# A change to a kernel

A Trainium2 kernel in Tile. Each change is traced through the code before it is run; then its result is given, and at the end why.

## The inputs

From the reference program:

~~~python
D_MODEL = 2048
BATCH = 1
SEQ = 256
DEPTH = 1
MIX_WIDTH = D_MODEL
ATTN_WIDTH = MIX_WIDTH // 2
SSM_WIDTH = MIX_WIDTH - ATTN_WIDTH
HEAD_DIM = 64
N_Q_HEADS = ATTN_WIDTH // HEAD_DIM
KV_RATIO = 8
N_KV_HEADS = N_Q_HEADS // KV_RATIO
KV_DIM = N_KV_HEADS * HEAD_DIM
WINDOW = 128
SSM_GROUP = 16
N_SSM_GROUPS = SSM_WIDTH // SSM_GROUP
STATE = 64
IN_COLS = ATTN_WIDTH + 2 * KV_DIM + SSM_WIDTH
D_FF = ((8 * D_MODEL // 3 + 255) // 256) * 256
CONV_WIDTH = 3
EPS = 1e-6
NEG = -1e30
kernel_name = "hybrid_swa_s5_convffn_sandwich_adaln"
_drawn_inputs = setup_inputs
def setup_inputs(seed: int = 0) -> dict:
    key = jax.random.key(seed)
    ks = jax.random.split(key, 32)
    nrm = jax.random.normal
    G, P, H = N_SSM_GROUPS, STATE, SSM_GROUP
    return {
        "x": nrm(ks[0], (BATCH, SEQ, D_MODEL), jnp.float32),
        "c": nrm(ks[1], (BATCH, D_MODEL), jnp.float32),
        "w_ada": nrm(ks[2], (DEPTH, D_MODEL, 6 * D_MODEL), jnp.float32) * (0.5 * D_MODEL ** -0.5),
        "b_ada": nrm(ks[3], (DEPTH, 6 * D_MODEL), jnp.float32) * 0.02,
        "g_pre_mix": 1.0 + 0.1 * nrm(ks[4], (DEPTH, D_MODEL), jnp.float32),
        "g_post_mix": 1.0 + 0.1 * nrm(ks[5], (DEPTH, D_MODEL), jnp.float32),
        "w_in": nrm(ks[6], (DEPTH, D_MODEL, IN_COLS), jnp.float32) * D_MODEL ** -0.5,
        "attn_sinks": nrm(ks[7], (DEPTH, N_Q_HEADS), jnp.float32),
        "lam_re": -0.5 + 0.01 * nrm(ks[8], (DEPTH, G, P), jnp.float32),
        "lam_im": jnp.pi * jnp.arange(P, dtype=jnp.float32)[None, None, :]
                  + 0.01 * nrm(ks[9], (DEPTH, G, P), jnp.float32),
        "log_step": jax.random.uniform(ks[10], (DEPTH, G), jnp.float32,
                                       minval=math.log(1e-3), maxval=math.log(1e-1)),
        "ssm_b_re": nrm(ks[11], (DEPTH, G, P, H), jnp.float32) * (2 * H) ** -0.5,
        "ssm_b_im": nrm(ks[12], (DEPTH, G, P, H), jnp.float32) * (2 * H) ** -0.5,
        "ssm_c_re": nrm(ks[13], (DEPTH, G, H, P), jnp.float32) * 0.5,
        "ssm_c_im": nrm(ks[14], (DEPTH, G, H, P), jnp.float32) * 0.5,
        "ssm_d": nrm(ks[15], (DEPTH, G, H), jnp.float32),
        "w_glu": nrm(ks[16], (DEPTH, SSM_WIDTH, SSM_WIDTH), jnp.float32) * SSM_WIDTH ** -0.5,
        "g_attn_out": 1.0 + 0.1 * nrm(ks[17], (DEPTH, ATTN_WIDTH), jnp.float32),
        "g_ssm_out": 1.0 + 0.1 * nrm(ks[18], (DEPTH, SSM_WIDTH), jnp.float32),
        "w_out": nrm(ks[19], (DEPTH, MIX_WIDTH, D_MODEL), jnp.float32) * MIX_WIDTH ** -0.5,
        "g_pre_ffn": 1.0 + 0.1 * nrm(ks[20], (DEPTH, D_MODEL), jnp.float32),
        "g_post_ffn": 1.0 + 0.1 * nrm(ks[21], (DEPTH, D_MODEL), jnp.float32),
        "w_up": nrm(ks[22], (DEPTH, D_MODEL, 2 * D_FF), jnp.float32) * D_MODEL ** -0.5,
        "conv_w": nrm(ks[23], (DEPTH, CONV_WIDTH, 2 * D_FF), jnp.float32) * CONV_WIDTH ** -0.5,
        "conv_b": nrm(ks[24], (DEPTH, 2 * D_FF), jnp.float32) * 0.01,
        "w_down": nrm(ks[25], (DEPTH, D_FF, D_MODEL), jnp.float32) * D_FF ** -0.5,
    }
def setup_inputs(seed=0):
    import zlib
    import numpy as np
    out = dict(_drawn_inputs(seed))
    spreads = {}
    factors = {'attn_sinks': 3.227, 'lam_re': 8.0, 'conv_b': 7.389}
    for name, (base, spread) in spreads.items():
        noise = np.random.default_rng([zlib.crc32(name.encode()), seed]).standard_normal(out[name].shape)
        drawn = base * np.exp(spread * noise) if base else spread * noise
        out[name] = __import__('jax').numpy.asarray(drawn.astype(out[name].dtype))
    for name, factor in factors.items():
        out[name] = (out[name] * factor).astype(out[name].dtype)
    return out
~~~

## The kernel

This version passes the check below.

~~~python
import math
from contextlib import ExitStack
import concourse.bass as bass
import concourse.tile as tile
from concourse import mybir
from concourse._compat import with_exitstack
F32 = mybir.dt.float32
F32R = mybir.dt.float32r
AF = mybir.ActivationFunctionType
ALU = mybir.AluOpType
AX = mybir.AxisListType
PSUM = bass.MemoryType.PSUM
DRAM = bass.MemoryType.DRAM
P = 128
D = 2048
KD = D // P
S = 256
FF = 5632
KF = FF // P
HD = 64
T = 8
NC = S // T
NQ = 32
SH = 16
EPS = 1e-6
NEG = -1e30
MAGIC = 12582912.0
TWO_PI = 2.0 * math.pi
TP1 = 6.28125
TP2 = 0.0019350051879882812
TP3 = TWO_PI - TP1 - TP2
SH_M, SC_M, GT_M, SH_F, SC_F, GT_F = range(6)
C1 = {}
_off = 0
for _n, _w in (("cT", 16), ("ident", 128), ("bT", 96), ("g_pre_mix", 16), ("g_pre_ffn", 16), ("g_post_ffn", 16),
               ("g_attn", 8), ("g_ssm", 8), ("sinks", 16), ("lam_re", 32), ("lam_im", 32), ("log_step", 32)):
    C1[_n] = (_off, _w)
    _off += _w
C1W = _off
def dap(ap, offset, dims):
    return bass.AP(tensor=ap.tensor, offset=ap.offset + offset, ap=[list(d) for d in dims])
@with_exitstack
def decoder_layer(ctx: ExitStack, tc: tile.TileContext, i, out, dbg=None, upto=99):
    nc = tc.nc
    ctx.enter_context(tc.manual_schedule(engines={mybir.EngineType.SP}))
    V, A, G, PE = nc.vector, nc.scalar, nc.gpsimd, nc.tensor
    const = ctx.enter_context(tc.tile_pool(name="const", bufs=1, reuse_waits="tile"))
    rawp = ctx.enter_context(tc.tile_pool(name="rawp", bufs=5, reuse_waits="tile"))
    keep = ctx.enter_context(tc.tile_pool(name="keep", bufs=1, reuse_waits="tile"))
    dram = ctx.enter_context(tc.tile_pool(name="dram", bufs=1, space=DRAM))
    psum = ctx.enter_context(tc.tile_pool(name="psum", bufs=1, space=PSUM))
    def bank(b, name):
        return psum.tile([P, 512], F32, tag=f"b{b}", name=name)
    cnt = [0]
    def raw(src, cols, name, q=None):
        cnt[0] += 1
        t = rawp.tile([P, 2048], F32, tag="raw", name=f"{name}_{cnt[0]}")
        (q or nc.sync).dma_start(t[:, :cols], src)
        return t
    def show(name, ap):
        if dbg is not None and name in dbg:
            nc.sync.dma_start(dbg[name], ap)
    c1 = const.tile([P, C1W], F32, name="c1")
    nc.sync.dma_start(c1, i["consts"])
    def col(name):
        o_, w_ = C1[name]
        return c1[:, o_:o_ + w_]
    ident = col("ident")
    x1 = keep.tile([P, 2, D], F32, tag="x", name="x1")
    nc.sync.dma_start(x1, i["x"])
    stat = const.tile([P, 64], F32, name="stat")
    neg_half = const.tile([P, 2], F32, name="neg_half")
    V.memset(neg_half, -0.5)
    ones = const.tile([P, P], F32, name="ones")
    V.memset(ones, 1.0)
    e_col = const.tile([P, NQ], F32, name="e_col")
    V.memset(e_col, math.e)
    csil = const.tile([P, KD], F32, name="csil")
    A.activation(csil, col("cT"), AF.Exp, scale=-1.0)
    V.tensor_scalar_add(csil, csil, 1.0)
    V.reciprocal(csil, csil)
    V.tensor_mul(csil, csil, col("cT"))
    cbc = keep.tile([P, D], F32, tag="cbc", name="cbc")
    def bcast_rows(src_cols, dst, b0):
        for n4 in range(4):
            ps = bank(b0 + n4 % 2, "ps_bc")
            for j in range(4):
                k = 4 * n4 + j
                PE.matmul(ps[:, j * P:(j + 1) * P], lhsT=src_cols[:, k:k + 1].to_broadcast([P, P]), rhs=ident,
                          start=True, stop=True)
            A.copy(dst[:, n4 * 512:(n4 + 1) * 512], ps)
    bcast_rows(csil, cbc, 6)
    ada = const.tile([P, 6 * KD], F32, name="ada")
    def ada_granule(vec, m):
        t = raw(i["w_ada"][vec, m], 2048, f"ada{vec}")
        V.tensor_tensor_reduce(t, t, cbc, 1.0, 0.0, ALU.mult, ALU.add,
                               accum_out=ada[:, vec * KD + m:vec * KD + m + 1])
    def acol(vec, m):
        return ada[:, vec * KD + m:vec * KD + m + 1]
    bp1 = const.tile([P, 6 * KD], F32, name="bp1")
    V.tensor_scalar_add(bp1, col("bT"), 1.0)
    shift = const.tile([P, 2, KD], F32, name="shift")
    scale = const.tile([P, 2, KD], F32, name="scale")
    def scale_col(which, vec, g, m):
        V.tensor_scalar(scale[:, which, m:m + 1], acol(vec, m), bp1[:, vec * KD + m:vec * KD + m + 1],
                        col(g)[:, m:m + 1], ALU.add, ALU.mult)
    def shift_col(which, vec, m):
        V.tensor_add(shift[:, which, m:m + 1], acol(vec, m), col("bT")[:, vec * KD + m:vec * KD + m + 1])
    def rstd_of(dst, sums, width, n):
        V.tensor_scalar(dst, sums, 1.0 / n, EPS, ALU.mult, ALU.add)
        G.tensor_tensor(dst, dst, neg_half[:, :width], ALU.pow)
    def act_affine(dst, src, s_, b_, *ops):
        A.activation(dst, src, AF.Identity, scale=s_, bias=b_)
    act = ctx.enter_context(tc.tile_pool(name="act", bufs=1, reuse_waits="tile"))
    s1 = ExitStack()
    p1 = s1.enter_context(tc.tile_pool(name="p1", bufs=1, reuse_waits="tile"))
    p2 = s1.enter_context(tc.tile_pool(name="p2", bufs=1, reuse_waits="tile"))
    hT = [act.tile([P, 8, S], F32, tag=f"A{j}", name=f"hT{j}") for j in range(2)]
    xn = p1.tile([P, 2, D], F32, tag="Z0", name="xn")
    for tt in range(2):
        A.activation(xn[:, tt], x1[:, tt], AF.Square, accum_out=stat[:, tt:tt + 1])
    rstd_of(stat[:, 2:4], stat[:, 0:2], 2, D)
    for tt in range(2):
        A.activation(xn[:, tt], x1[:, tt], AF.Copy, scale=stat[:, 2 + tt:3 + tt])
    for k in range(0, KD, 2):
        ps = bank(6 + (k // 2) % 2, "ps_xt")
        for kk in range(2):
            for tt in range(2):
                PE.transpose(ps[:, kk * S + tt * P:kk * S + (tt + 1) * P], xn[:, tt, (k + kk) * P:(k + kk + 1) * P], ident)
        A.copy(hT[k // 8][:, k % 8:k % 8 + 2].rearrange("p a b -> p (a b)"), ps)
    t1 = p1.tile([P, 4096], F32, tag="Z1", name="t1")
    t1o = [0]
    def tmp1(*dims):
        n = math.prod(dims)
        t = t1[:, t1o[0]:t1o[0] + n]
        t1o[0] += n
        if len(dims) > 1:
            names = "abcd"[:len(dims)]
            t = t.rearrange(f"p ({' '.join(names)}) -> p {' '.join(names)}", **dict(zip(names, dims)))
        return t
    b_in = tmp1(2, NQ, SH)
    G.dma_start(b_in, i["ssm_b"])
    b_re, b_im = b_in[:, 0], b_in[:, 1]
    lr, li = col("lam_re"), col("lam_im")
    dt, mag, ang, nn, rr, ab, sn, cs = (tmp1(NQ) for _ in range(8))
    G.tensor_tensor(dt, e_col, col("log_step"), ALU.pow)
    V.tensor_mul(mag, lr, dt)
    G.tensor_tensor(mag, e_col, mag, ALU.pow)
    V.tensor_mul(ang, li, dt)
    V.tensor_scalar(nn, ang, 1.0 / TWO_PI, MAGIC, ALU.mult, ALU.add)
    V.tensor_scalar_add(nn, nn, -MAGIC)
    V.scalar_tensor_tensor(rr, nn, -TP1, ang, ALU.mult, ALU.add)
    V.scalar_tensor_tensor(rr, nn, -TP2, rr, ALU.mult, ALU.add)
    V.scalar_tensor_tensor(rr, nn, -TP3, rr, ALU.mult, ALU.add)
    V.tensor_scalar(rr, rr, 3.1415925, -3.1415925, ALU.min, ALU.max)
    V.scalar_tensor_tensor(ab, rr, -1.0, rr, ALU.mult, ALU.max)
    half_pi = const.tile([P, 1], F32, name="half_pi")
    V.memset(half_pi, math.pi / 2)
    A.activation(sn, rr, AF.Sin)
    A.activation(cs, ab, AF.Sin, scale=-1.0, bias=half_pi)
    pw = [const.tile([P, NQ, T + 1], F32, name=f"pw{r}") for r in range(3)]
    V.memset(pw[0][:, :, 0:1], 1.0)
    V.memset(pw[1][:, :, 0:1], 0.0)
    V.tensor_mul(pw[0][:, :, 1], mag, cs)
    V.tensor_mul(pw[1][:, :, 1], mag, sn)
    ptmp = tmp1(NQ, 4)
    for n in (1, 2, 4):
        t = ptmp[:, :, :n]
        sr = pw[0][:, :, n:n + 1].to_broadcast([P, NQ, n])
        si = pw[1][:, :, n:n + 1].to_broadcast([P, NQ, n])
        zr, zi = (pw[r][:, :, 1:n + 1] for r in range(2))
        orr, oi = (pw[r][:, :, n + 1:2 * n + 1] for r in range(2))
        V.tensor_mul(orr, zr, sr)
        V.tensor_mul(t, zi, si)
        V.tensor_sub(orr, orr, t)
        V.tensor_mul(oi, zr, si)
        V.tensor_mul(t, zi, sr)
        V.tensor_add(oi, oi, t)
    V.tensor_scalar_mul(pw[2], pw[1], -1.0)
    rv = [tmp1(NQ, T) for r in range(2)]
    for j in range(T):
        for r in range(2):
            G.tensor_copy(rv[r][:, :, j], pw[r][:, :, T - j])
    den, t0, am1, fr, fi = (tmp1(NQ) for _ in range(5))
    a_re, a_im = pw[0][:, :, 1], pw[1][:, :, 1]
    V.tensor_mul(den, lr, lr)
    V.tensor_mul(t0, li, li)
    V.tensor_add(den, den, t0)
    V.reciprocal(den, den)
    V.tensor_scalar_add(am1, a_re, -1.0)
    V.tensor_mul(fr, am1, lr)
    V.tensor_mul(t0, a_im, li)
    V.tensor_add(fr, fr, t0)
    V.tensor_mul(fr, fr, den)
    V.tensor_mul(fi, a_im, lr)
    V.tensor_mul(t0, am1, li)
    V.tensor_sub(fi, fi, t0)
    V.tensor_mul(fi, fi, den)
    bb = p1.tile([P, 2, NQ, SH], F32, tag="bb", name="bb")
    btmp = tmp1(NQ, SH)
    frb = fr.unsqueeze(2).to_broadcast([P, NQ, SH])
    fib = fi.unsqueeze(2).to_broadcast([P, NQ, SH])
    V.tensor_mul(bb[:, 0], b_re, frb)
    V.tensor_mul(btmp, b_im, fib)
    V.tensor_sub(bb[:, 0], bb[:, 0], btmp)
    V.tensor_mul(bb[:, 1], b_im, frb)
    V.tensor_mul(btmp, b_re, fib)
    V.tensor_add(bb[:, 1], bb[:, 1], btmp)
    QN = 4
    def cmul(dst, p_re, p_im, m_re, m_im, op, tmp):
        V.tensor_mul(dst, p_re, m_re)
        V.tensor_mul(tmp, p_im, m_im)
        V.tensor_tensor(dst, dst, tmp, op)
    def bp(t):
        return t.unsqueeze(3).to_broadcast([P, QN, T, SH])
    def bm(t):
        return t.unsqueeze(2).to_broadcast([P, QN, T, SH])
    W = p1.tile([P, NQ, 2, P], F32, tag="WM", name="W")
    tmp = tmp1(QN, T, SH)
    def w_chunk(qc):
        qs = slice(qc * QN, (qc + 1) * QN)
        wt = act.tile([P, 2, QN, T, SH], F32, tag=f"B{qc % 2}", name=f"wt{qc}")
        rr_, ri_ = rv[0][:, qs], rv[1][:, qs]
        br_, bi_ = bb[:, 0, qs], bb[:, 1, qs]
        cmul(wt[:, 0], bp(rr_), bp(ri_), bm(br_), bm(bi_), ALU.subtract, tmp)
        cmul(wt[:, 1], bp(rr_), bp(ri_), bm(bi_), bm(br_), ALU.add, tmp)
        for q2 in range(QN // 2):
            ps = bank(7, "ps_wt")
            for qq in range(2):
                for r in range(2):
                    PE.transpose(ps[:, (qq * 2 + r) * P:(qq * 2 + r + 1) * P],
                                 wt[:, r, q2 * 2 + qq].rearrange("p a b -> p (a b)"), ident)
            q = qc * QN + q2 * 2
            A.copy(W[:, q:q + 2].rearrange("p a b c -> p (a b c)"), ps)
    czd = p2.tile([P, 2048], F32, tag="X", name="czd")
    c_in = czd[:, 0:1024].rearrange("p (a b c) -> p a b c", a=2, b=NQ)
    ztmp = czd[:, 1152:1664].rearrange("p (a b c) -> p a b c", a=QN, b=T)
    G.dma_start(c_in, i["ssm_c"])
    Z = []
    def z_chunk(qc):
        if qc == 0:
            Z.extend(p1.tile([P, NQ, T, SH], F32, tag=f"Z{r}", name=f"Z{r}") for r in range(2))
        qs = slice(qc * QN, (qc + 1) * QN)
        pr, pi, pn = (pw[r][:, qs, :T] for r in range(3))
        cr_, ci_ = c_in[:, 0, qs], c_in[:, 1, qs]
        cmul(Z[0][:, qs], bp(pr), bp(pi), bm(cr_), bm(ci_), ALU.subtract, ztmp)
        cmul(Z[1][:, qs], bp(pn), bp(pr), bm(cr_), bm(ci_), ALU.subtract, ztmp)
    W_AT = (2, 3, 4, 6, 7, 8, 9, 10)
    Z_AT = (11, 12, 14, 15)
    accA = [bank(b, f"accA{b}") for b in range(7)]
    for k in range(KD):
        hk = hT[k // 8][:, k % 8]
        with tc.high_priority():
            ada_granule(SC_M, k)
            ada_granule(SH_M, k)
            wt = raw(i["w_in_a"][k], 1792, "win")
            scale_col(0, SC_M, "g_pre_mix", k)
            shift_col(0, SH_M, k)
            A.activation(hk, hk, AF.Identity, scale=scale[:, 0, k:k + 1], bias=shift[:, 0, k:k + 1])
        for ct in range(14):
            PE.matmul(accA[ct // 2][:, (ct % 2) * S:(ct % 2 + 1) * S], lhsT=wt[:, ct * P:(ct + 1) * P], rhs=hk,
                      start=(k == 0 and ct % 2 == 0), stop=(k == KD - 1), skip_group_check=True)
        if k in W_AT:
            w_chunk(W_AT.index(k))
        if k in Z_AT:
            z_chunk(Z_AT.index(k))
    wb, rw = {}, {}
    def ld_winb(k4):
        wb[k4] = raw(i["w_in_b"][k4], 2048, "winb")
    def ld_row(n):
        rw[n] = raw(i["w_row"][n // KD, n % KD], 2048, "wrow")
    accB = []
    def mm_winb(k4):
        if k4 == 0:
            accB.extend(bank(b, f"accB{b}") for b in range(2))
        wt = wb.pop(k4)
        for kk in range(4):
            k = 4 * k4 + kk
            for ct in range(4):
                PE.matmul(accB[ct // 2][:, (ct % 2) * S:(ct % 2 + 1) * S], lhsT=wt[:, kk * 512 + ct * P:kk * 512 + (ct + 1) * P],
                          rhs=hT[k // 8][:, k % 8], start=(k == 0 and ct % 2 == 0), stop=(k == KD - 1), skip_group_check=True)
    cpad = const.tile([P, KD, 32], F32, name="cpad")
    G.memset(cpad, 0.0)
    G.tensor_copy(cpad[:, :, 0], csil)
    g1r = const.tile([P, 512], F32, name="g1r")
    rowps = []
    def mm_row(n):
        with tc.high_priority():
            mm_row_(n)
    def mm_row_(n):
        k = n % KD
        if k == 0:
            rowps.append(bank(4, "rowps"))
        t = rw.pop(n)
        ps = rowps[-1]
        for j in range(4):
            PE.matmul(ps[32 * j:32 * j + 32, :], lhsT=cpad[:, k], rhs=t[:, j * 512:(j + 1) * 512], start=(k == 0),
                      stop=(k == KD - 1), tile_position=(0, 32 * j), skip_group_check=True)
        if n == 2 * KD - 1:
            s2r = rawp.tile([P, 2048], F32, tag="raw", name="s2r")
            A.copy(s2r[:, :512], ps)
            pc = bank(4, "ps_s2")
            for j in range(4):
                PE.matmul(pc[:, j * 4:j * 4 + 4], lhsT=s2r[:, j * P:(j + 1) * P], rhs=ident[:, 0:P:32], start=True, stop=True)
            V.tensor_copy(ada[:, SC_F * KD:(SC_F + 1) * KD].rearrange("p (a b) -> p b a", a=4),
                          pc[:, :KD].rearrange("p (b a) -> p b a", b=4))
        elif k == KD - 1:
            A.copy(g1r, ps)
    ld_winb(0)
    ld_winb(1)
    uT = act.tile([P, 8, T, NC], F32, tag="B0", name="uT")
    ud = dram.tile([8, T, SH, 8, NC], F32, name="ud")
    U = act.tile([P, 64, NC], F32, tag="B1", name="U")
    for b in range(4):
        (A.copy if b % 2 == 0 else V.tensor_copy)(
            uT[:, 2 * b:2 * b + 2], accA[b].rearrange("p (m c j) -> p m j c", m=2, j=T))
        for m in (2 * b, 2 * b + 1):
            nc.sync.dma_start(ud[m].rearrange("j h g c -> (h g) j c"), uT[:, m])
    for b in range(4):
        nc.sync.dma_start(U[:, 16 * b:16 * b + 16].rearrange("p (m g) c -> p m (g c)", m=2),
                          ud[2 * b:2 * b + 2].rearrange("m j h g c -> (j h) m (g c)"))
    ld_winb(2)
    ld_winb(3)
    for n in range(10):
        ld_row(n)
    kT = p2.tile([P, S], F32, name="kT")
    vT = p2.tile([P, S], F32, name="vT")
    A.copy(kT, accA[4][:, :S])
    A.copy(vT, accA[4][:, S:])
    vtok = p2.tile([P, 2, P], F32, name="vtok")
    ps = bank(7, "ps_vt")
    for tt in range(2):
        PE.transpose(ps[:, tt * P:(tt + 1) * P], vT[:, tt * P:(tt + 1) * P], ident)
    A.copy(vtok.rearrange("p a b -> p (a b)"), ps[:, :2 * P])
    for qc in range(len(Z_AT), 8):
        z_chunk(qc)
    Vs = p2.tile([P, NQ, 2, NC], F32, tag="V", name="Vs")
    for vb in range(4):
        ps = bank((7, 2, 3, 7)[vb], "ps_v")
        for q8 in range(8):
            q = vb * 8 + q8
            for r in range(2):
                o_ = (q8 * 2 + r) * NC
                for g2 in range(2):
                    PE.matmul(ps[g2 * HD:(g2 + 1) * HD, o_:o_ + NC], lhsT=W[:, q, r, g2 * HD:(g2 + 1) * HD],
                              rhs=U[:, 2 * q + g2], start=True, stop=True, tile_position=(0, HD * g2),
                              skip_group_check=True)
        A.copy(Vs[:, vb * 8:vb * 8 + 8].rearrange("p q r c -> p (q r c)"), ps)
    X = p2.tile([P, NQ, 2, NC], F32, tag="X", name="X")
    V.memset(X[:, :, :, 0:1], 0.0)
    V.tensor_copy(X[:, :, :, 1], Vs[:, :, :, 0])
    a8 = p2.tile([P, 2, NQ, 2], F32, name="a8")
    for r in range(2):
        G.tensor_copy(a8[:, 0, :, r], pw[0][:, :, T])
        G.tensor_copy(a8[:, 1, :, r], pw[2 - r][:, :, T])
    st1 = p2.tile([P, NQ, 2], F32, name="st1")
    st2 = p2.tile([P, NQ, 2], F32, name="st2")
    def scan(c0, c1):
        for c in range(c0, c1):
            V.tensor_mul(st1, X[:, :, :, c], a8[:, 0])
            V.tensor_mul(st2, X[:, :, ::-1, c], a8[:, 1])
            V.tensor_add(st1, st1, Vs[:, :, :, c])
            V.tensor_add(X[:, :, :, c + 1], st1, st2)
    bd = act.tile([P, 2, NQ, 2 * SH], F32, tag="B0", name="bd")
    dd = p2.tile([P, T, SH], F32, name="dd")
    G.dma_start(dd, i["d_diag"])
    G.memset(bd, 0.0)
    for g2 in range(2):
        A.copy(bd[g2 * HD:(g2 + 1) * HD, :, :, g2 * SH:(g2 + 1) * SH], bb[g2 * HD:(g2 + 1) * HD])
    kd = p1.tile([P, T, P], F32, tag="bb", name="kd")
    def k_half(half):
        ps = bank((2, 3)[half], "ps_k")
        for q8 in range(4):
            for r in range(2):
                for q4 in range(4):
                    q = (half * 4 + q8) * 4 + q4
                    PE.matmul(ps[q4 * 32:(q4 + 1) * 32, q8 * P:(q8 + 1) * P], lhsT=bd[:, r, q],
                              rhs=Z[r][:, q].rearrange("p a b -> p (a b)"), start=(r == 0), stop=(r == 1),
                              tile_position=(0, 32 * q4), skip_group_check=True)
        hs = slice(half * 4, half * 4 + 4)
        A.copy(kd[:, hs].rearrange("p a b -> p (a b)"), ps)
        V.tensor_add(kd[:, hs, :SH], kd[:, hs, :SH], dd[:, hs])
    M = p1.tile([P, 64, P], F32, tag="WM", name="M")
    for n in range(4):
        G.memset(M[:, n * 16:n * 16 + 16], 0.0)
    scan(1, NC - 1)
    for n in range(10):
        mm_row(n)
    mm_winb(0)
    mm_winb(1)
    k_half(0)
    k_half(1)
    kdd = dram.tile([T, P, P], F32, name="kdd")
    nc.sync.dma_start(kdd.rearrange("a p b -> p a b"), kd)
    mm_winb(2)
    mm_winb(3)
    for n in range(10, 12):
        ld_row(n)
        mm_row(n)
    for ii in range(T):
        nc.sync.dma_start(M[ii * SH:(ii + 1) * SH, :, ii * SH:],
                          dap(kdd, 0, [[P, SH], [SH * P, 64], [1, P - ii * SH]]))
    qT = act.tile([P, 8, S], F32, tag="A0", name="qT")
    for b, src in enumerate((accA[5], accA[6], accB[0], accB[1])):
        (V.tensor_copy if b % 2 else A.copy)(qT[:, 2 * b:2 * b + 2].rearrange("p a b -> p (a b)"), src)
    X2 = [p2.tile([P, NQ // 2, 2, 2, NC], F32, tag="V", name="X2a"), act.tile([P, NQ // 2, 2, 2, NC], F32, tag="B0", name="X2b")]
    for half in range(2):
        G.memset(X2[half], 0.0)
        for g2 in range(2):
            rows = slice(g2 * HD, (g2 + 1) * HD)
            A.copy(X2[half][rows, :, :, g2], X[rows, half * 16:half * 16 + 16])
    zy = p2.tile([P, 2, T, 8, SH], F32, tag="X", name="zy")
    for yb in range(4):
        ps = bank((7, 3)[yb % 2], "ps_y")
        for n4 in range(4):
            n = yb * 4 + n4
            cs_ = slice(n4 * P, (n4 + 1) * P)
            for g4 in range(4):
                PE.matmul(ps[32 * g4:32 * g4 + 32, cs_], lhsT=U[:, 4 * n + g4], rhs=M[:, 4 * n + g4], start=True, stop=False,
                          tile_position=(0, 32 * g4), skip_group_check=True)
            for r in range(2):
                for q2 in range(2):
                    q = 2 * n + q2
                    PE.matmul(ps[HD * q2:HD * q2 + HD, cs_], lhsT=X2[q // 16][:, q % 16, r].rearrange("p a b -> p (a b)"),
                              rhs=Z[r][:, q].rearrange("p a b -> p (a b)"), start=False, stop=(r == 1),
                              tile_position=(0, HD * q2), skip_group_check=True)
        n8 = (yb % 2) * 4
        A.activation(zy[:, yb // 2, :, n8:n8 + 4].rearrange("p j n h -> p n j h"),
                     ps.rearrange("p (n j h) -> p n j h", n=4, j=T), AF.Gelu_apprx_tanh)
    zT = act.tile([P, 2, 4, NC, T], F32, tag="B1", name="zT")
    def z_part(n):
        ps = bank((7, 3)[n % 2], "ps_z")
        for jj in range(4):
            PE.transpose(ps[:, jj * P:(jj + 1) * P], zy[:, n // 2, (n % 2) * 4 + jj].rearrange("p a b -> p (a b)"), ident)
        for jj in range(4):
            (A.copy if jj % 2 else V.tensor_copy)(
                zT[:, n // 2, :, :, (n % 2) * 4 + jj], ps[:, jj * P:(jj + 1) * P].rearrange("p (a b) -> p a b", a=4))
    mask = p2.tile([P, 3 * P], F32, name="mask")
    G.dma_start(mask, i["mask"])
    ast = p2.tile([P, 16, 6], F32, name="ast")
    prob = {}
    pso = {}
    def att_scores(n):
        hp, h2 = n // 2, n % 2
        hd = hp + 8 * h2
        rows = slice(h2 * HD, (h2 + 1) * HD)
        pss = bank(h2, "ps_s")
        PE.matmul(pss[:, :P], lhsT=qT[rows, hp, :P], rhs=kT[rows, :P], start=True, stop=True)
        PE.matmul(pss[:, P:3 * P], lhsT=qT[rows, hp, P:], rhs=kT[rows, :], start=True, stop=True)
        s_ = p2.tile([P, 3 * P], F32, tag="s", name="s_", bufs=4)
        V.scalar_tensor_tensor(s_, pss[:, :3 * P], HD ** -0.5, mask, ALU.mult, ALU.add)
        st = ast[:, hd]
        sink = col("sinks")[:, hd:hd + 1]
        V.reduce_max(st[:, 0:1], s_[:, :P], axis=AX.X)
        V.reduce_max(st[:, 1:2], s_[:, P:], axis=AX.X)
        V.tensor_scalar(st[:, 0:2], st[:, 0:2], sink, -1.0, ALU.max, ALU.mult)
        A.activation(s_[:, :P], s_[:, :P], AF.Exp, bias=st[:, 0:1], accum_out=st[:, 2:3])
        A.activation(s_[:, P:], s_[:, P:], AF.Exp, bias=st[:, 1:2], accum_out=st[:, 3:4])
        A.activation(st[:, 4:6], st[:, 0:2], AF.Exp, bias=sink)
        V.tensor_add(st[:, 2:4], st[:, 2:4], st[:, 4:6])
        V.reciprocal(st[:, 2:4], st[:, 2:4])
        V.tensor_scalar_mul(s_[:, :P], s_[:, :P], st[:, 2:3])
        V.tensor_scalar_mul(s_[:, P:], s_[:, P:], st[:, 3:4])
        prob[n] = s_
    def att_values(n):
        hp, h2 = n // 2, n % 2
        rows = slice(h2 * HD, (h2 + 1) * HD)
        s_ = prob.pop(n)
        psp = bank((2, 5)[h2], "ps_p")
        for b in range(3):
            PE.transpose(psp[:, b * P:(b + 1) * P], s_[:, b * P:(b + 1) * P], ident)
        pT = p2.tile([P, 3 * P], F32, tag="pT", name="pT", bufs=2)
        A.copy(pT, psp[:, :3 * P])
        if h2 == 0:
            pso[hp] = bank(6, "ps_o")
        cp = dict(tile_position=(0, h2 * HD), skip_group_check=True)
        o = pso[hp]
        PE.matmul(o[rows, :P], lhsT=vtok[:, 0, rows], rhs=pT[:, :P], start=True, stop=True, **cp)
        PE.matmul(o[rows, P:S], lhsT=vtok[:, 0, rows], rhs=pT[:, P:2 * P], start=True, stop=False, **cp)
        PE.matmul(o[rows, P:S], lhsT=vtok[:, 1, rows], rhs=pT[:, 2 * P:], start=False, stop=True, **cp)
        if h2 == 1:
            A.copy(qT[:, hp], pso.pop(hp)[:, :S])
    wg_ = []
    LAG = 2
    for n in range(16 + LAG):
        if n < 16:
            att_scores(n)
        if n >= LAG:
            att_values(n - LAG)
        if n in (8, 9, 10, 11):
            z_part(n - 8)
        for m in (2 * n, 2 * n + 1):
            if m + 12 < 32:
                ld_row(m + 12)
                mm_row(m + 12)
            if m + 12 in (25, 27, 29, 31):
                wg_.append(raw(i["w_glu"][len(wg_)], 2048, "wglu"))
    att = qT
    def split(hi, lo, src):
        A.copy(hi, src)
        V.tensor_sub(lo, src, hi.bitcast(F32))
    def rms_rows(pools, ps, name):
        ms, r0, t = (p_.tile([P, S], F32, tag=tag, bufs=bufs, name=f"rms_{name}") for p_, tag, bufs in pools)
        V.tensor_scalar(ms, ps, 1.0 / 1024, EPS, ALU.mult, ALU.add)
        A.activation(r0, ms, AF.Sqrt)
        V.reciprocal(r0, r0)
        V.tensor_mul(t, r0, r0)
        V.tensor_mul(t, t, ms)
        V.tensor_scalar(t, t, -0.5, 1.5, ALU.mult, ALU.add)
        V.tensor_mul(r0, r0, t)
        return r0
    s1.close()
    s2 = ExitStack()
    hilo = [s2.enter_context(tc.tile_pool(name="hilo", bufs=4, reuse_waits="tile"))]
    def hl(src, name, cols=1024):
        h = hilo[0].tile([P, 1024], F32R, tag="hi", name=f"h_{name}")
        l = hilo[0].tile([P, 1024], F32R, tag="lo", name=f"l_{name}")
        split(h[:, :cols], l[:, :cols], src)
        return h, l
    p3 = s2.enter_context(tc.tile_pool(name="p3", bufs=1, reuse_waits="tile"))
    zh = p3.tile([P, 8, S], F32R, name="zh")
    zl = p3.tile([P, 8, S], F32R, name="zl")
    zf = zT.rearrange("p n m c j -> p (n m) (c j)")
    for m in range(0, 8, 2):
        split(zh[:, m:m + 2], zl[:, m:m + 2], zf[:, m:m + 2])
    psq = bank(5, "psq_a")
    for m in range(8):
        sq = p3.tile([P, S], F32, tag="sq", name="sqa", bufs=2)
        A.activation(sq, att[:, m], AF.Square)
        PE.matmul(psq[:, :S], lhsT=ones, rhs=sq, start=(m == 0), stop=(m == 7))
    r_att = rms_rows(((p3, "rms0", 1), (p3, "rms1", 1), (p3, "rms2", 1)), psq[:, :S], "att")
    mh = [None, None]
    ml = [None, None]
    mh[0] = act.tile([P, 8, S], F32R, tag="A1", name="mh0")
    ml[0] = act.tile([P, 8, S], F32R, tag="B0", name="ml0")
    for m in range(8):
        V.scalar_tensor_tensor(att[:, m], att[:, m], col("g_attn")[:, m:m + 1], r_att, ALU.mult, ALU.mult)
        if m % 4 == 3:
            sl = slice(m - 3, m + 1)
            split(mh[0][:, sl], ml[0][:, sl], att[:, sl])
    ssm = p3.tile([P, 8, S], F32, name="ssm")
    psq = bank(7, "psq_s")
    for c2 in range(4):
        wg = wg_[c2]
        for cc in range(2):
            ct = 2 * c2 + cc
            wh, wl = hl(wg[:, cc * 1024:(cc + 1) * 1024], "glu")
            ps = bank(ct % 4, "ps_g")
            n = 0
            for k in range(8):
                for l_, r_ in ((wh, zh), (wh, zl), (wl, zh)):
                    PE.matmul(ps[:, :S], lhsT=l_[:, k * P:(k + 1) * P], rhs=r_[:, k], start=(n == 0), stop=(n == 23))
                    n += 1
            sg = p3.tile([P, S], F32, tag="sg", name="sg", bufs=2)
            A.activation(sg, ps[:, :S], AF.Sigmoid)
            V.tensor_mul(ssm[:, ct], sg, zf[:, ct])
            sq = p3.tile([P, S], F32, tag="sq", name="sqs", bufs=2)
            A.activation(sq, ssm[:, ct], AF.Square)
            PE.matmul(psq[:, :S], lhsT=ones, rhs=sq, start=(ct == 0), stop=(ct == 7), skip_group_check=True)
    bg = raw(i["bg_row"], 1024, "bg")
    V.scalar_tensor_tensor(g1r, g1r, 1.0, bg[:, :512], ALU.add, ALU.add)
    V.tensor_mul(g1r, g1r, bg[:, 512:1024])
    G1 = p3.tile([P, D], F32, name="G1")
    for j in range(4):
        ps = bank(4 + j % 2, "ps_g1")
        PE.matmul(ps, lhsT=ident[:, 32 * j:32 * j + 1].to_broadcast([P, P]), rhs=g1r, start=True, stop=True)
        A.copy(G1[:, j * 512:(j + 1) * 512], ps)
    r_ssm = rms_rows(((p3, "rms0", 1), (p3, "rms3", 1), (p3, "rms2", 1)), psq[:, :S], "ssm")
    mh[1] = act.tile([P, 8, S], F32R, tag="A0", name="mh1")
    ml[1] = act.tile([P, 8, S], F32R, tag="B1", name="ml1")
    for m in range(8):
        V.scalar_tensor_tensor(ssm[:, m], ssm[:, m], col("g_ssm")[:, m:m + 1], r_ssm, ALU.mult, ALU.mult)
        if m % 2:
            split(mh[1][:, m - 1:m + 1], ml[1][:, m - 1:m + 1], ssm[:, m - 1:m + 1])
    show("mh0", mh[0].bitcast(F32))
    show("mh1", mh[1].bitcast(F32))
    def proj_tokens(acc, kk, nk, hi, lo, wh, wl, half, tts=(0, 1)):
        for tt in tts:
            tk = slice(tt * P, (tt + 1) * P)
            for a_, b_, first, last in ((hi, wh, True, False), (hi, wl, False, False), (lo, wh, False, True)):
                for n2 in range(2):
                    PE.matmul(acc[tt * 4 + half * 2 + n2], lhsT=a_[:, tk], rhs=b_[:, n2 * 512:(n2 + 1) * 512],
                              start=(kk == 0 and first), stop=(kk == nk - 1 and last))
    TAIL = 2
    acc = [bank(b, f"mix{b}") for b in range(8)]
    held = []
    for k in range(KD):
        wo = raw(i["w_out"][k], 2048, "wout")
        for half in range(2):
            wh, wl = hl(wo[:, half * 1024:(half + 1) * 1024], "wout")
            args = (acc, k, KD, mh[k // 8][:, k % 8], ml[k // 8][:, k % 8], wh, wl, half)
            if k < KD - TAIL:
                proj_tokens(*args)
            else:
                held.append(args)
        ada_granule(SH_F, k)
        shift_col(1, SH_F, k)
    for k in range(KD):
        scale_col(1, SC_F, "g_pre_ffn", k)
    for tt in range(2):
        for args in held:
            proj_tokens(*args, tts=(tt,))
    def finish_rows(pool, tt, acc, Gr, dst, o):
        cnt[0] += 1
        prod = rawp.tile([P, D], F32, tag="raw", name=f"prod_{cnt[0]}")
        for n in range(4):
            sl = slice(n * 512, (n + 1) * 512)
            junk = pool.tile([P, 512], F32, tag="junk", name="junk", bufs=1)
            A.activation(junk, acc[tt * 4 + n], AF.Square, accum_out=stat[:, o + n:o + n + 1])
            V.tensor_mul(prod[:, sl], acc[tt * 4 + n], Gr[:, sl])
        V.reduce_sum(stat[:, o + 4:o + 5], stat[:, o:o + 4], axis=AX.X)
        rstd_of(stat[:, o + 5:o + 6], stat[:, o + 4:o + 5], 1, D)
        for n in range(4):
            sl = slice(n * 512, (n + 1) * 512)
            V.scalar_tensor_tensor(dst[:, tt, sl], prod[:, sl], stat[:, o + 5:o + 6], x1[:, tt, sl], ALU.mult, ALU.add)
    hx = [(0, "A1"), (1, "A0")], [(0, "B0"), (1, "B1")]
    h2h = [act.tile([P, 8, S], F32R, tag=t, name=f"h2h{t}") for t in ("A1", "A0")]
    h2l = [act.tile([P, 8, S], F32R, tag=t, name=f"h2l{t}") for t in ("B0", "B1")]
    for tt in range(2):
        finish_rows(p3, tt, acc, G1, x1, 8 + 16 * tt)
        o = 16 + 16 * tt
        for n in range(4):
            junk = p3.tile([P, 512], F32, tag="junk", name="junk", bufs=1)
            A.activation(junk, x1[:, tt, n * 512:(n + 1) * 512], AF.Square, accum_out=stat[:, o + n:o + n + 1])
        V.reduce_sum(stat[:, o + 4:o + 5], stat[:, o:o + 4], axis=AX.X)
        rstd_of(stat[:, o + 5:o + 6], stat[:, o + 4:o + 5], 1, D)
        diag = p3.tile([P, P], F32, tag="diag", name="diag", bufs=2)
        V.tensor_scalar_mul(diag, ident, stat[:, o + 5:o + 6])
        for k4 in range(4):
            ps = bank(tt * 4 + k4, "ps_x2")
            for kk in range(4):
                k = k4 * 4 + kk
                PE.matmul(ps[:, kk * P:(kk + 1) * P], lhsT=x1[:, tt, k * P:(k + 1) * P], rhs=diag, start=True, stop=True)
            hf = p3.tile([P, 4, P], F32, tag="hf", name="hf", bufs=2)
            for kk in range(4):
                k = k4 * 4 + kk
                (V.tensor_scalar if kk % 2 else act_affine)(hf[:, kk], ps[:, kk * P:(kk + 1) * P], scale[:, 1, k:k + 1],
                                                            shift[:, 1, k:k + 1], ALU.mult, ALU.add)
            ks = slice((k4 * 4) % 8, (k4 * 4) % 8 + 4)
            tk = slice(tt * P, (tt + 1) * P)
            split(h2h[k4 // 2][:, ks, tk], h2l[k4 // 2][:, ks, tk], hf)
    show("x1", x1)
    show("h2", h2h[0].bitcast(F32))
    s2.close()
    if upto <= 3:
        return
    hilo[0] = ctx.enter_context(tc.tile_pool(name="hilo2", bufs=4, reuse_waits="tile"))
    p4 = ctx.enter_context(tc.tile_pool(name="p4", bufs=1, reuse_waits="tile"))
    ffa = p4.tile([P, KF, S], F32, name="ffa")
    cw = p4.tile([P, 2, KF, 4], F32, name="cw")
    G.dma_start(cw, i["conv"])
    def up_tile(f, vg):
        wu = raw(i["w_up"][f, vg], 2048, "wup")
        ps = bank((2 * f + vg) % 6, "ps_u")
        n = 0
        for half in range(2):
            wh, wl = hl(wu[:, half * 1024:(half + 1) * 1024], "wup")
            for k in range(8):
                for l_, r_ in ((wh, h2h), (wh, h2l), (wl, h2h)):
                    PE.matmul(ps[:, :S], lhsT=l_[:, k * P:(k + 1) * P], rhs=r_[half][:, k], start=(n == 0), stop=(n == 47))
                    n += 1
        w_ = cw[:, vg, f]
        y = p4.tile([P, S], F32, tag=f"y{vg}", name=f"y{vg}", bufs=2)
        A.activation(y, ps[:, :S], AF.Identity, scale=w_[:, 2:3], bias=w_[:, 3:4])
        V.scalar_tensor_tensor(y[:, 1:], ps[:, :S - 1], w_[:, 1:2], y[:, 1:], ALU.mult, ALU.add)
        V.scalar_tensor_tensor(y[:, 2:], ps[:, :S - 2], w_[:, 0:1], y[:, 2:], ALU.mult, ALU.add)
        return y
    for f in range(KF):
        yv = up_tile(f, 0)
        yg = up_tile(f, 1)
        A.activation(yg, yg, AF.Gelu_apprx_tanh)
        V.tensor_mul(ffa[:, f], yg, yv)
        if 4 <= f < 4 + KD:
            ada_granule(GT_F, f - 4)
    show("ffa", ffa)
    if upto <= 4:
        return
    g2c = p4.tile([P, KD], F32, name="g2c")
    V.tensor_add(g2c, ada[:, GT_F * KD:], bp1[:, GT_F * KD:])
    V.tensor_mul(g2c, g2c, col("g_post_ffn"))
    G2 = p4.tile([P, D], F32, name="G2")
    bcast_rows(g2c, G2, 6)
    acc = [bank(b, f"dn{b}") for b in range(8)]
    held = []
    for f in range(KF):
        wd = raw(i["w_down"][f], 2048, "wdn")
        fh = p4.tile([P, S], F32R, tag="fh", name="fh", bufs=3)
        fl = p4.tile([P, S], F32R, tag="fl", name="fl", bufs=3)
        split(fh, fl, ffa[:, f])
        for half in range(2):
            wh, wl = hl(wd[:, half * 1024:(half + 1) * 1024], "wdn")
            args = (acc, f, KF, fh, fl, wh, wl, half)
            if f < KF - TAIL:
                proj_tokens(*args)
            else:
                held.append(args)
    for tt in range(2):
        for args in held:
            proj_tokens(*args, tts=(tt,))
        finish_rows(p4, tt, acc, G2, x1, 48 + 8 * tt)
        nc.sync.dma_start(out[tt * P:(tt + 1) * P], x1[:, tt])
def _layout(x, c, w_ada, b_ada, g_pre_mix, g_post_mix, w_in, attn_sinks, lam_re, lam_im, log_step, ssm_b_re, ssm_b_im,
            ssm_c_re, ssm_c_im, ssm_d, w_glu, g_attn_out, g_ssm_out, w_out, g_pre_ffn, g_post_ffn, w_up, conv_w, conv_b,
            w_down):
    import numpy as np
    a = {}
    f32 = np.float32
    def cols(v):
        return v.reshape(-1, P).T
    def state(v):
        return v.reshape(NQ, 2, HD).transpose(1, 2, 0).reshape(P, NQ)
    pair = np.concatenate([np.concatenate([np.arange(HD) + h * HD for h in (m, m + 8)]) for m in range(8)])
    feat = np.arange(1024).reshape(8, 8, SH).transpose(0, 2, 1).reshape(-1)
    zfeat = (np.arange(2)[:, None, None, None] * 32 + np.arange(4)[None, :, None, None]
             + np.arange(8)[None, None, :, None] * 4) * SH + np.arange(SH)
    zfeat = zfeat.reshape(-1)
    parts = {
        "cT": cols(c[0]), "ident": np.eye(P, dtype=f32), "bT": cols(b_ada[0]), "g_pre_mix": cols(g_pre_mix[0]),
        "g_pre_ffn": cols(g_pre_ffn[0]), "g_post_ffn": cols(g_post_ffn[0]), "g_attn": cols(g_attn_out[0][pair]),
        "g_ssm": cols(g_ssm_out[0][zfeat]), "sinks": np.broadcast_to(attn_sinks[0][None], (P, 16)),
        "lam_re": state(lam_re[0]), "lam_im": state(lam_im[0]),
        "log_step": state(np.broadcast_to(log_step[0][:, None], (64, HD))),
    }
    a["consts"] = np.concatenate([parts[n] for n in C1], axis=1)
    a["x"] = x[0].reshape(2, P, D).transpose(1, 0, 2)
    a["w_ada"] = w_ada[0].T.reshape(6, KD, P, D)
    w = w_in[0]
    wq, wk, wv, wu = w[:, :1024][:, pair], w[:, 1024:1152], w[:, 1152:1280], w[:, 1280:]
    wu = wu[:, feat]
    a["w_in_a"] = np.concatenate([wu, wk, wv, wq[:, :512]], axis=1).reshape(KD, P, 1792)
    def state4(v):
        return v.reshape(NQ, 2, HD, SH).transpose(1, 2, 0, 3).reshape(P, 1, NQ, SH)
    a["ssm_b"] = np.concatenate([state4(v) for v in (ssm_b_re[0], ssm_b_im[0])], axis=1)
    a["ssm_c"] = np.concatenate([state4(v.transpose(0, 2, 1)) for v in (ssm_c_re[0], ssm_c_im[0])], axis=1)
    d = np.zeros((64, SH, SH), f32)
    d[:, np.arange(SH), np.arange(SH)] = ssm_d[0]
    a["d_diag"] = d.reshape(T, P, SH).transpose(1, 0, 2)
    a["w_in_b"] = wq[:, 512:].reshape(4, 4, P, 512).transpose(0, 2, 1, 3).reshape(4, P, 2048)
    qi, kj = np.arange(P)[:, None], np.arange(P)[None, :]
    own, prev = np.where(kj <= qi, 0.0, NEG), np.where(kj > qi, 0.0, NEG)
    a["mask"] = np.concatenate([own, prev, own], axis=1).astype(f32)
    a["w_row"] = w_ada[0].reshape(KD, P, 6, D).transpose(2, 0, 1, 3)[[GT_M, SC_F]]
    bg = np.zeros((P, 2, 512), f32)
    bg[::32, 0] = b_ada[0][2 * D:3 * D].reshape(4, 512)
    bg[::32, 1] = g_post_mix[0].reshape(4, 512)
    a["bg_row"] = bg.reshape(P, 1024)
    wg = w_glu[0][zfeat][:, zfeat]
    a["w_glu"] = wg.reshape(8, P, 4, 2, P).transpose(2, 1, 3, 0, 4).reshape(4, P, 2048)
    rows = np.concatenate([pair, 1024 + zfeat])
    a["w_out"] = w_out[0][rows].reshape(KD, P, D)
    a["w_up"] = w_up[0].reshape(KD, P, 2, KF, P).transpose(3, 2, 1, 0, 4).reshape(KF, 2, P, 2048)
    cv = np.concatenate([conv_w[0], conv_b], axis=0)
    a["conv"] = cv.reshape(4, 2, KF, P).transpose(3, 1, 2, 0)
    a["w_down"] = w_down[0].reshape(KF, P, D)
    return {k: np.ascontiguousarray(v) for k, v in a.items()}
def kernel(**inputs):
    import concourse.bacc as bacc
    import numpy as np
    from concourse.bass_utils import run_bass_kernel_spmd
    nc = bacc.Bacc("TRN2", target_bir_lowering=False, num_devices=1)
    arrays, args = {}, {}
    for name, a in _layout(**{k: np.asarray(v) for k, v in inputs.items()}).items():
        arrays[f"in_{name}_dram"] = a
        args[name] = nc.dram_tensor(f"in_{name}_dram", a.shape, mybir.dt.from_np(a.dtype), kind="ExternalInput").ap()
    out = nc.dram_tensor("out_0_dram", (S, D), F32, kind="ExternalOutput").ap()
    with tile.TileContext(nc, schedule_with_timeline_sim=True) as tc:
        decoder_layer(tc, args, out)
    r = run_bass_kernel_spmd(nc, [arrays], core_ids=[0])
    return r.results[0]["out_0_dram"].reshape(1, S, D)
~~~

## The check

Each version is built for the chip and then run in the instruction-level simulator with its race detector on. The run must end, and the outputs must be finite and agree with the reference within bounds. A version can fail by a data race, a semaphore race, a deadlock, NaN or inf, wrong values, a read of memory that it has not written, or a refusal by the build. The simulator fills memory that was never written with NaN and refuses most reads of bytes that still belong to an earlier tile. Tile gives a tile its slot at its first write; tiles of one tag take their slots in the order in which the code first writes them, while other ready work may be reordered; a deadlock over slots is found when the kernel is built.

## Change 1, to the kernel above

~~~diff
--- before.py
+++ after.py
@@ -71,8 +71,10 @@
     stat = const.tile([P, 64], F32, name="stat")
     neg_half = const.tile([P, 2], F32, name="neg_half")
     V.memset(neg_half, -0.5)
-    ones = const.tile([P, P], F32, name="ones")
+    ones = const.tile([P, 32], F32, name="ones")
     V.memset(ones, 1.0)
+    ones32 = const.tile([P, P], F32, name="ones32")
+    V.memset(ones32, 1.0 / 32)
     e_col = const.tile([P, NQ], F32, name="e_col")
     V.memset(e_col, math.e)
     csil = const.tile([P, KD], F32, name="csil")
@@ -499,6 +501,14 @@
     def split(hi, lo, src):
         A.copy(hi, src)
         V.tensor_sub(lo, src, hi.bitcast(F32))
+    def sum_part(ps, sq, m):
+        j = m % 4
+        PE.matmul(ps[32 * j:32 * j + 32, S:], lhsT=ones[:, :32], rhs=sq, start=(m < 4), stop=(m >= 4),
+                  tile_position=(0, 32 * j), skip_group_check=True)
+    def sum_all(ps):
+        t = p3.tile([P, S], F32, tag="rms0", name="sums")
+        A.copy(t, ps[:, S:])
+        PE.matmul(ps[:, :S], lhsT=ones32, rhs=t, start=True, stop=True, skip_group_check=True)
     def rms_rows(pools, ps, name):
         ms, r0, t = (p_.tile([P, S], F32, tag=tag, bufs=bufs, name=f"rms_{name}") for p_, tag, bufs in pools)
         V.tensor_scalar(ms, ps, 1.0 / 1024, EPS, ALU.mult, ALU.add)
@@ -511,23 +521,24 @@
         return r0
     s1.close()
     s2 = ExitStack()
-    hilo = [s2.enter_context(tc.tile_pool(name="hilo", bufs=4, reuse_waits="tile"))]
+    hilo = [s2.enter_context(tc.tile_pool(name="hilo", bufs=8, reuse_waits="tile"))]
     def hl(src, name, cols=1024):
         h = hilo[0].tile([P, 1024], F32R, tag="hi", name=f"h_{name}")
         l = hilo[0].tile([P, 1024], F32R, tag="lo", name=f"l_{name}")
         split(h[:, :cols], l[:, :cols], src)
         return h, l
     p3 = s2.enter_context(tc.tile_pool(name="p3", bufs=1, reuse_waits="tile"))
-    zh = p3.tile([P, 8, S], F32R, name="zh")
-    zl = p3.tile([P, 8, S], F32R, name="zl")
+    zh = p3.tile([P, 8, S], F32R, tag="zh", name="zh")
+    zl = p3.tile([P, 8, S], F32R, tag="zl", name="zl")
     zf = zT.rearrange("p n m c j -> p (n m) (c j)")
     for m in range(0, 8, 2):
         split(zh[:, m:m + 2], zl[:, m:m + 2], zf[:, m:m + 2])
     psq = bank(5, "psq_a")
     for m in range(8):
-        sq = p3.tile([P, S], F32, tag="sq", name="sqa", bufs=2)
+        sq = p3.tile([P, S], F32, tag="sq", name="sqa", bufs=4)
         A.activation(sq, att[:, m], AF.Square)
-        PE.matmul(psq[:, :S], lhsT=ones, rhs=sq, start=(m == 0), stop=(m == 7))
+        sum_part(psq, sq, m)
+    sum_all(psq)
     r_att = rms_rows(((p3, "rms0", 1), (p3, "rms1", 1), (p3, "rms2", 1)), psq[:, :S], "att")
     mh = [None, None]
     ml = [None, None]
@@ -538,7 +549,7 @@
         if m % 4 == 3:
             sl = slice(m - 3, m + 1)
             split(mh[0][:, sl], ml[0][:, sl], att[:, sl])
-    ssm = p3.tile([P, 8, S], F32, name="ssm")
+    ssm = zf
     psq = bank(7, "psq_s")
     for c2 in range(4):
         wg = wg_[c2]
@@ -554,9 +565,10 @@
             sg = p3.tile([P, S], F32, tag="sg", name="sg", bufs=2)
             A.activation(sg, ps[:, :S], AF.Sigmoid)
             V.tensor_mul(ssm[:, ct], sg, zf[:, ct])
-            sq = p3.tile([P, S], F32, tag="sq", name="sqs", bufs=2)
+            sq = p3.tile([P, S], F32, tag="sq", name="sqs", bufs=4)
             A.activation(sq, ssm[:, ct], AF.Square)
-            PE.matmul(psq[:, :S], lhsT=ones, rhs=sq, start=(ct == 0), stop=(ct == 7), skip_group_check=True)
+            sum_part(psq, sq, ct)
+    sum_all(psq)
     bg = raw(i["bg_row"], 1024, "bg")
     V.scalar_tensor_tensor(g1r, g1r, 1.0, bg[:, :512], ALU.add, ALU.add)
     V.tensor_mul(g1r, g1r, bg[:, 512:1024])
@@ -565,15 +577,24 @@
         ps = bank(4 + j % 2, "ps_g1")
         PE.matmul(ps, lhsT=ident[:, 32 * j:32 * j + 1].to_broadcast([P, P]), rhs=g1r, start=True, stop=True)
         A.copy(G1[:, j * 512:(j + 1) * 512], ps)
-    r_ssm = rms_rows(((p3, "rms0", 1), (p3, "rms3", 1), (p3, "rms2", 1)), psq[:, :S], "ssm")
+    r_ssm = rms_rows(((p3, "rms0", 1), (p3, "rms1", 1), (p3, "rms2", 1)), psq[:, :S], "ssm")
     mh[1] = act.tile([P, 8, S], F32R, tag="A0", name="mh1")
-    ml[1] = act.tile([P, 8, S], F32R, tag="B1", name="ml1")
+    ml[1] = p3.tile([P, 8, S], F32R, tag="zh", name="ml1")
     for m in range(8):
         V.scalar_tensor_tensor(ssm[:, m], ssm[:, m], col("g_ssm")[:, m:m + 1], r_ssm, ALU.mult, ALU.mult)
         if m % 2:
             split(mh[1][:, m - 1:m + 1], ml[1][:, m - 1:m + 1], ssm[:, m - 1:m + 1])
     show("mh0", mh[0].bitcast(F32))
     show("mh1", mh[1].bitcast(F32))
+    def proj_held(acc, held, tt):
+        tk = slice(tt * P, (tt + 1) * P)
+        for n in range(4):
+            half, n2 = n // 2, n % 2
+            mine = [h_ for h_ in held if h_[7] == half]
+            for g, (_, kk, nk, hi, lo, wh, wl, _) in enumerate(mine):
+                for a_, b_, last in ((hi, wh, False), (hi, wl, False), (lo, wh, True)):
+                    PE.matmul(acc[tt * 4 + n], lhsT=a_[:, tk], rhs=b_[:, n2 * 512:(n2 + 1) * 512],
+                              start=False, stop=(kk == nk - 1 and last))
     def proj_tokens(acc, kk, nk, hi, lo, wh, wl, half, tts=(0, 1)):
         for tt in tts:
             tk = slice(tt * P, (tt + 1) * P)
@@ -581,7 +602,7 @@
                 for n2 in range(2):
                     PE.matmul(acc[tt * 4 + half * 2 + n2], lhsT=a_[:, tk], rhs=b_[:, n2 * 512:(n2 + 1) * 512],
                               start=(kk == 0 and first), stop=(kk == nk - 1 and last))
-    TAIL = 2
+    TAIL = 4
     acc = [bank(b, f"mix{b}") for b in range(8)]
     held = []
     for k in range(KD):
@@ -597,10 +618,7 @@
         shift_col(1, SH_F, k)
     for k in range(KD):
         scale_col(1, SC_F, "g_pre_ffn", k)
-    for tt in range(2):
-        for args in held:
-            proj_tokens(*args, tts=(tt,))
-    def finish_rows(pool, tt, acc, Gr, dst, o):
+    def finish_rows(pool, tt, acc, Gr, dst, o, store=None):
         cnt[0] += 1
         prod = rawp.tile([P, D], F32, tag="raw", name=f"prod_{cnt[0]}")
         for n in range(4):
@@ -613,9 +631,13 @@
         for n in range(4):
             sl = slice(n * 512, (n + 1) * 512)
             V.scalar_tensor_tensor(dst[:, tt, sl], prod[:, sl], stat[:, o + 5:o + 6], x1[:, tt, sl], ALU.mult, ALU.add)
+            if store is not None:
+                nc.sync.dma_start(store[tt * P:(tt + 1) * P, sl], dst[:, tt, sl])
     hx = [(0, "A1"), (1, "A0")], [(0, "B0"), (1, "B1")]
     h2h = [act.tile([P, 8, S], F32R, tag=t, name=f"h2h{t}") for t in ("A1", "A0")]
     h2l = [act.tile([P, 8, S], F32R, tag=t, name=f"h2l{t}") for t in ("B0", "B1")]
+    for tt in range(2):
+        proj_held(acc, held, tt)
     for tt in range(2):
         finish_rows(p3, tt, acc, G1, x1, 8 + 16 * tt)
         o = 16 + 16 * tt
@@ -624,6 +646,7 @@
             A.activation(junk, x1[:, tt, n * 512:(n + 1) * 512], AF.Square, accum_out=stat[:, o + n:o + n + 1])
         V.reduce_sum(stat[:, o + 4:o + 5], stat[:, o:o + 4], axis=AX.X)
         rstd_of(stat[:, o + 5:o + 6], stat[:, o + 4:o + 5], 1, D)
+        hfs = p3.tile([P, KD, P], F32, tag=("zl", "zh")[tt], name="hfs")
         diag = p3.tile([P, P], F32, tag="diag", name="diag", bufs=2)
         V.tensor_scalar_mul(diag, ident, stat[:, o + 5:o + 6])
         for k4 in range(4):
@@ -631,7 +654,7 @@
             for kk in range(4):
                 k = k4 * 4 + kk
                 PE.matmul(ps[:, kk * P:(kk + 1) * P], lhsT=x1[:, tt, k * P:(k + 1) * P], rhs=diag, start=True, stop=True)
-            hf = p3.tile([P, 4, P], F32, tag="hf", name="hf", bufs=2)
+            hf = hfs[:, k4 * 4:k4 * 4 + 4]
             for kk in range(4):
                 k = k4 * 4 + kk
                 (V.tensor_scalar if kk % 2 else act_affine)(hf[:, kk], ps[:, kk * P:(kk + 1) * P], scale[:, 1, k:k + 1],
@@ -644,7 +667,7 @@
     s2.close()
     if upto <= 3:
         return
-    hilo[0] = ctx.enter_context(tc.tile_pool(name="hilo2", bufs=4, reuse_waits="tile"))
+    hilo[0] = ctx.enter_context(tc.tile_pool(name="hilo2", bufs=5, reuse_waits="tile"))
     p4 = ctx.enter_context(tc.tile_pool(name="p4", bufs=1, reuse_waits="tile"))
     ffa = p4.tile([P, KF, S], F32, name="ffa")
     cw = p4.tile([P, 2, KF, 4], F32, name="cw")
@@ -678,7 +701,7 @@
     g2c = p4.tile([P, KD], F32, name="g2c")
     V.tensor_add(g2c, ada[:, GT_F * KD:], bp1[:, GT_F * KD:])
     V.tensor_mul(g2c, g2c, col("g_post_ffn"))
-    G2 = p4.tile([P, D], F32, name="G2")
+    G2 = keep.tile([P, D], F32, tag="cbc", name="G2")
     bcast_rows(g2c, G2, 6)
     acc = [bank(b, f"dn{b}") for b in range(8)]
     held = []
@@ -690,15 +713,14 @@
         for half in range(2):
             wh, wl = hl(wd[:, half * 1024:(half + 1) * 1024], "wdn")
             args = (acc, f, KF, fh, fl, wh, wl, half)
-            if f < KF - TAIL:
+            if f < KF - 2:
                 proj_tokens(*args)
             else:
                 held.append(args)
     for tt in range(2):
-        for args in held:
-            proj_tokens(*args, tts=(tt,))
-        finish_rows(p4, tt, acc, G2, x1, 48 + 8 * tt)
-        nc.sync.dma_start(out[tt * P:(tt + 1) * P], x1[:, tt])
+        proj_held(acc, held, tt)
+    for tt in range(2):
+        finish_rows(p4, tt, acc, G2, x1, 48 + 8 * tt, out)
 def _layout(x, c, w_ada, b_ada, g_pre_mix, g_post_mix, w_in, attn_sinks, lam_re, lam_im, log_step, ssm_b_re, ssm_b_im,
             ssm_c_re, ssm_c_im, ssm_d, w_glu, g_attn_out, g_ssm_out, w_out, g_pre_ffn, g_post_ffn, w_up, conv_w, conv_b,
             w_down):
~~~

### Trace

1. The hunks, in order.
   - `ones` shrinks to [P,32]; `ones32` [P,P] of 1/32 is new in `const`.
   - `sum_part` and `sum_all` are new. They use columns S: and :S of the `psq` bank and a `"sums"` tile of tag `rms0`.
   - `hilo` goes from 4 to 8 buffers; `zh`/`zl` get tags; `sq` goes from 2 to 4 buffers. Both sums of squares use the new helpers.
   - `ssm = zf` aliases `zT` (act tag B1). `r_ssm` moves from `rms3` to `rms1`, and `ml[1]` from B1 to p3 tag `zh`.
   - `proj_held` is new and `TAIL` is 4. Both held calls now run before both `finish_rows` calls.
   - `finish_rows` stores each 512-column piece to `out`.
   - `hf` becomes a slice of `hfs`, in tag `zl` then `zh`.
   - `hilo2` has 5 buffers, `G2` takes the keep tag `cbc`, and the down projection holds its last 2 `f`.

2. Are the new sums right? `sum_part` for m=0 writes partitions 0-31, columns 256-511, with `start=True`; m=4 writes the same place with `start=False, stop=True`. m=3 and m=7 do the same on partitions 96-127. The Trainium skill's PSUM page states that a starting matmul clears written bits over the whole bank, but only on the quadrants it writes. The m=1 start therefore leaves quadrant 0 alone, and m=4 accumulates on m=0. After m=7, every row of quadrant j holds the column sums of m=j plus m=j+4. All 128 partitions are written, so `A.copy(t, ps[:, S:])` reads no stale byte.

3. `sum_all` multiplies `t` by `ones32`: 128 rows, each quadrant repeated 32 times, times 1/32, which is exact in binary. The result in every output row is the total of the eight parts, as the old ones-matmul gave. Its `start=True` clears bits for the bank; the data in S: stays and has already been copied. Does the copy collide with this matmul? The matmul reads `t`, which the copy writes, so it follows the copy. `rms_rows` then reads `psq[:, :S]`, which that matmul wrote.

4. Operand legality. The stationary operand `ones[:, :32]` has K=128, M=32; the output starts at partition 32j with `tile_position=(0, 32 * j)`, so the column position matches the output start. 256 fp32 from column 256 end exactly at the 2 KiB bank. No other line reads `ones`, and its memset covers all 32 columns. `p3` is assigned before `sum_all` is first called.

5. Can `rms0` with one buffer lock up? The first writes run sums(att), ms(att), sums(ssm), ms(ssm). `ms(att)` is first written from `psq`, after the matmul that reads the sums tile, so that slot is free by then. The last read of `ms(att)` is `V.tensor_mul(t, t, ms)`, before the ssm sum. For `rms1`, `r_att` is last read in the eight `att` scalings; these depend on nothing from the ssm half, and `r_ssm`'s square root comes later. No cycle.

6. Does the alias `ssm = zf` destroy something still needed? `zh`/`zl` are split from all of `zf` before the GLU loop, and the matmuls read only these. For ct=0, `V.tensor_mul(ssm[:, ct], sg, zf[:, ct])` is same-address in place; ct=7 touches only column block 7. The layouts agree: [P,8,256]. B1 is now released after the last `split` of `ssm`, and its next tenant `h2l[1]` is first written after `proj_held`. Closed.

7. `ml[1]` in tag `zh`: its first write comes after `r_ssm`, which needs every GLU matmul's result, so the readers of `zh` are done. `hfs` for tt=0 takes `zl`, whose last readers are the same matmuls. For tt=1 it takes `zh`, after `proj_held` has read `ml[1]` for both halves of the tokens. Sizes: `hfs` 16×128×4 = 8192 B, `zh` 8×256×4 = 8192 B. Each `hf` slice is four written 128-column blocks before its split.

8. Held tiles. With `TAIL = 4`, k=12..15 with two halves hold 8 pairs, and `hilo` has exactly 8. Would a ninth allocation block? None follows in s2. k=12's first pair waits only for pairs of k=8, whose matmuls are already issued. Tuples have 8 entries with `half` at index 7, so `mine` has 4 members. Each bank n receives 12 more products, `start=False`, ending at kk=15 with `stop`. The banks were started at k=0. In the down projection f=42,43 hold 4 of 5 pairs and 2 of 3 `fh`/`fl`. Closed.

9. PSUM order later. `ps_x2` takes banks tt*4+k4, after `finish_rows` has read that `acc`; the held matmuls for tt=1 are all issued earlier. PE needs nothing from `finish_rows` before finishing them, so no wait runs backwards.

10. Space in s2. `const`: 1664+256+8+128+512+128+64+384+384+128+128+4+3456+2048+2048 = 11340, about 11392 with two small tiles padded to 32 B. `rawp` 40960, `keep` 24576, `act` 32768: together 109696. `hilo` 8×2×4096 = 65536. `p3`: zh, zl, G1 24576; sq 4096; rms 3072; sg 2048; junk 2048; diag 1024 = 36864. Total 212096, against 208 KiB = 212992 by the SBUF page's approximate figure. It fits by less than 900 B. The unchanged attention phase adds `p1` 69632 and `p2` 32128 to 109696, 211456, so a similar fill is already demanded. In the FFN: 109696 + 40960 + 45056+1408+4096+64+6144+2048 = 209472. This fits.

11. `G2` over `cbc`: the last reader of `cbc` is `ada_granule(GT_F, 15)` at f=19, and `g2c` depends on that result. The `rawp` tenants keep their order; `wg_` plus `bg` still take five, and both `prod` tiles come after the weight loads. The sync queue keeps code order.

12. Stores: each piece of `dst` is stored after its only final write; rows and 512-column pieces are disjoint, and nothing rewrites `x1` afterwards. The DMA carries the tile dependency on that write.

13. No place led to a failure. The riskiest item is the s2 space, closed at 212096 bytes under 212992 though that limit is quoted as approximate. The riskiest access is the split accumulation in `psq`, closed by `start=(m < 4)` with one quadrant per j. A pass is forecast, with a refusal for space the main residual risk.

Verdict before the run: it passes the check (chance of passing: 86 in 100).

### Result

The version passed the check.

## Why change 1 passed

A near version deadlocked:

~~~text
DeadlockException: Deadlock detected!
Tile ml1_2524 (needed by I-2528, InstTensorTensor from kernel.py::503) is waiting for a slot of tag 'B1' of pool 'act' (bufs=1); all of that tag's slots are held by zT_1564.
Tile h_wout_3007 (needed by I-3009, InstTensorCopy from kernel.py::502) is waiting for a slot of tag 'hi' of pool 'hilo' (bufs=8); all of that tag's slots are held by h_wout_2855, h_wout_2871, h_wout_2893, h_wout_2909, h_wout_2931, h_wout_2947, h_wout_2969, h_wout_2985.
If the tiles on a line above must be live at the same time, raise bufs= for their tag or give some of them another tag.
  line 788, in kernel: with tile.TileContext(nc, schedule_with_timeline_sim=True) as tc:
~~~

From that version to this one:

~~~diff
--- before.py
+++ after.py
@@ -580,5 +580,5 @@
     r_ssm = rms_rows(((p3, "rms0", 1), (p3, "rms1", 1), (p3, "rms2", 1)), psq[:, :S], "ssm")
     mh[1] = act.tile([P, 8, S], F32R, tag="A0", name="mh1")
-    ml[1] = act.tile([P, 8, S], F32R, tag="B1", name="ml1")
+    ml[1] = p3.tile([P, 8, S], F32R, tag="zh", name="ml1")
     for m in range(8):
         V.scalar_tensor_tensor(ssm[:, m], ssm[:, m], col("g_ssm")[:, m:m + 1], r_ssm, ALU.mult, ALU.mult)
@@ -647,5 +647,5 @@
         V.reduce_sum(stat[:, o + 4:o + 5], stat[:, o:o + 4], axis=AX.X)
         rstd_of(stat[:, o + 5:o + 6], stat[:, o + 4:o + 5], 1, D)
-        hfs = p3.tile([P, KD, P], F32, tag=("zh", "zl")[tt], name="hfs")
+        hfs = p3.tile([P, KD, P], F32, tag=("zl", "zh")[tt], name="hfs")
         diag = p3.tile([P, P], F32, tag="diag", name="diag", bufs=2)
         V.tensor_scalar_mul(diag, ident, stat[:, o + 5:o + 6])
~~~

The weakest place is `ssm = zf`, because it keeps `zT` live in act tag B1 until the scaled `ssm` has been split. The line that keeps it right is `ml[1] = p3.tile([P, 8, S], F32R, tag="zh", name="ml1")`.

In the near version `ml1` asked for B1 instead. Its first write is the split at m=1, which needs B1's single slot. `zT` cannot leave that slot before the subtraction that makes this write has itself read `ssm`, nor before the splits for m=3, 5 and 7, which write the same `ml1` tile, have read it. The message says exactly this: `ml1_2524` waits for B1, held by `zT_1564`.

The second message line follows from the first. The last product of each step from k=8 onward reads `ml[1]` with `wh`, so their `hi` weight tiles stay held. The eight `h_wout` tiles are likely the two halves of k=8 to 11, and the waiting tile k=12's first half.

Tag `zh` is free by then: `r_ssm` needs every GLU sum, so all matmuls reading `zh` are done. The rule, that a tile takes its slot at its first write once the earlier tenant's accesses are over, comes from the check's text and the message. The old kernel kept B1 for `ml1` safely because `ssm` was a separate p3 tile, so `zT` was finished earlier.

The trace in hindsight. Steps 6 and 7 decided it: the first keeps B1 for the aliased `ssm` until its last split, and the second shows `zh` free before `ml1`'s first write. Neither spells out the cycle that B1 would have given, and step 13 ranks space and `psq` as the main risks instead.

The recounted sums agree: 11392 for `const`, 109696 for the shared pools, 36864 for `p3`, 212096 in s2, 211456 in the attention phase and 209472 in the FFN. Step 8's 8 pairs and 12 products per bank also hold.

The result settles the open doubt over the space in s2, which rested on an approximate limit. That pass is the simulator's; a chip run is not run.

To carry over. When a tile becomes an alias of an older tile, check that no tile takes the older tile's single-slot tag if its first write itself reads the alias or a later read of the alias depends on that write.
